# A change to a kernel

A Trainium2 kernel in Tile for eight cores. Each change is traced through the code before it is run; then its result is given, and at the end why.

## The inputs

From the reference program:

~~~python
D_MODEL = 1024
BATCH = 1
SEQ = 1024
DEPTH = 2
N_META = 16
BLOCK = 128
WINDOW = 128
A_HEADS = 8
A_KV_HEADS = 2
A_HEAD_DIM = 64
A_WIDTH = A_HEADS * A_HEAD_DIM
B_HEADS = 8
B_NOPE_DIM = 64
B_ROPE_DIM = 32
B_V_DIM = 64
B_WIDTH = B_HEADS * B_V_DIM
Q_LORA_RANK = 256
KV_LORA_RANK = 128
MIX_WIDTH = A_WIDTH + B_WIDTH
IN_SIZES = (A_WIDTH, A_KV_HEADS * A_HEAD_DIM, A_KV_HEADS * A_HEAD_DIM, A_WIDTH,
            Q_LORA_RANK, KV_LORA_RANK, B_ROPE_DIM, B_WIDTH)
IN_WIDTH = 2 * A_WIDTH + 2 * A_KV_HEADS * A_HEAD_DIM + Q_LORA_RANK + KV_LORA_RANK + B_ROPE_DIM + B_WIDTH
N_BUCKETS = 32
MAX_DISTANCE = 128
ROPE_THETA = 10000.0
EPS = 1e-6
kernel_name = "hymba_swa_mla_hybrid_encoder"
_drawn_inputs = setup_float32
def setup_float32(seed: int = 0) -> dict:
    key = jax.random.key(0)
    ks = jax.random.split(key, 16)
    f32 = jnp.float32
    nrm = lambda k, s, sc: jax.random.normal(k, s, f32) * sc
    gain = lambda k, s: 1.0 + 0.1 * jax.random.normal(k, s, f32)
    return {
        "x": nrm(ks[0], (BATCH, SEQ, D_MODEL), 1.0),
        "meta_tokens": nrm(ks[1], (N_META, D_MODEL), 1.0),
        "rel_bias_table": nrm(ks[2], (N_BUCKETS, A_HEADS), 0.5),
        "norm_in": gain(ks[3], (DEPTH, D_MODEL)),
        "w_in": nrm(ks[4], (DEPTH, D_MODEL, IN_WIDTH), D_MODEL ** -0.5),
        "sink_a": nrm(ks[5], (DEPTH, A_HEADS), 0.5),
        "norm_q_lat": gain(ks[6], (DEPTH, Q_LORA_RANK)),
        "w_uq": nrm(ks[7], (DEPTH, Q_LORA_RANK, B_HEADS * (B_NOPE_DIM + B_ROPE_DIM)), Q_LORA_RANK ** -0.5),
        "norm_kv_lat": gain(ks[8], (DEPTH, KV_LORA_RANK)),
        "w_ukv": nrm(ks[9], (DEPTH, KV_LORA_RANK, B_HEADS * (B_NOPE_DIM + B_V_DIM)), KV_LORA_RANK ** -0.5),
        "norm_out_a": gain(ks[10], (DEPTH, A_WIDTH)),
        "norm_out_b": gain(ks[11], (DEPTH, B_WIDTH)),
        "w_out": nrm(ks[12], (DEPTH, MIX_WIDTH, D_MODEL), MIX_WIDTH ** -0.5),
        "norm_final": gain(ks[13], (D_MODEL,)),
    }
def setup_float32(seed=0):
    import zlib
    import numpy as np
    out = dict(_drawn_inputs(seed))
    spreads = {}
    factors = {'sink_a': 8.0}
    for name, (base, spread) in spreads.items():
        noise = np.random.default_rng([zlib.crc32(name.encode()), seed]).standard_normal(out[name].shape)
        drawn = base * np.exp(spread * noise) if base else spread * noise
        out[name] = __import__('jax').numpy.asarray(drawn.astype(out[name].dtype))
    for name, factor in factors.items():
        out[name] = (out[name] * factor).astype(out[name].dtype)
    return out
def setup_inputs():
    return {k: jnp.asarray(v).astype(jnp.bfloat16) for k, v in setup_float32(0).items()}
~~~

## The kernel

This version passes the check below. Parts that the changes do not touch are left out, as marked.

~~~python
import numpy as np
import ml_dtypes
import concourse.bass as bass
from concourse import mybir
BF = mybir.dt.bfloat16
F32 = mybir.dt.float32
I32 = mybir.dt.int32
ET = mybir.EngineType
AF = mybir.ActivationFunctionType
OP = mybir.AluOpType
AX = mybir.AxisListType
ALL = [list(range(8))]
EPS = 1e-6
CORES = ("core_a", "core_b", "hbm")
NEG = -30000.0
SEG2 = 400
SEG3 = SEG2 + 511
NVEC = SEG3 + 256
BUCKET_STARTS = [0, 1, 2, 3, 4, 5, 6, 7, 8, 12, 16, 23, 32, 46, 64, 91]
def input_shard_spec():
    return {
        "x": (None, CORES, None),
        "meta_tokens": (CORES, None),
        "w_uq": (None, None, CORES),
        "w_ukv": (None, None, CORES),
    }
def _bucket(rel):
    n = abs(rel)
    b = max(i for i, s in enumerate(BUCKET_STARTS) if n >= s)
    return b + (16 if rel > 0 else 0)
def _onehot():
    m = np.zeros((33, NVEC), np.float32)
    for x in range(SEG2):
        m[_bucket(x - SEG2), x] = 1.0
    for x in range(511):
        rel = x - 255
        if abs(rel) <= 128:
            m[_bucket(rel), SEG2 + x] = 1.0
        else:
            m[32, SEG2 + x] = 1.0
    m[32, SEG3:] = 1.0
    return m.astype(ml_dtypes.bfloat16)
def _perms():
    m = np.zeros((128, 264), np.float32)
    m[:, 0:128] = np.eye(128)
    m[:, 128:256] = np.fliplr(np.eye(128))
    for p in range(8):
        m[p, 256 + (p ^ 1)] = 1.0
    return m.astype(ml_dtypes.bfloat16)
def _rope(scale):
    half = 16
    freqs = (10000.0 ** (-np.arange(half, dtype=np.float32) / half)).astype(np.float32)
    pos = np.zeros((8, 130), np.float32)
    for r in range(8):
        pos[r, :128] = 16 + 128 * r + np.arange(128)
        pos[r, 128:] = 2 * r + np.arange(2)
    ang = pos.reshape(1, -1) * freqs[:, None]
    c, s = np.cos(ang), np.sin(ang)
    return (np.concatenate([c, c, -s, s], 0) * scale).astype(np.float32)
class Op:
    def __init__(self, ways, deps, new, use, at, tail):
        self.ways, self.deps, self.new, self.use, self.at, self.tail = ways, list(deps), new, use, at, tail
        self.end = None
class Order:
    BUFS = {"pa": 4, "ps": 3, "pv": 1}
    def __init__(self, alloc):
        self.alloc, self.ops, self.tiles, self.users = alloc, [], {}, {}
        self.queue = {t: [] for t in self.BUFS}
    def op(self, eng, dur, fn, deps=(), new=None, use=(), at=0, tail=0, alt=None):
        o = Op([(eng, dur, fn)] + ([alt] if alt else []), deps, new, use, at, tail)
        self.ops.append(o)
        for k in tuple(use) + ((new[0],) if new else ()):
            self.users.setdefault(k, []).append(o)
        return o
    def emit(self, o, way, end=0.0):
        if o.new:
            self.tiles[o.new[0]] = self.alloc(o.new[1])
            self.queue[o.new[1]].append(o.new[0])
        way[2]()
        o.eng, o.end = way[0], end
    def now(self, *ops):
        for o in ops:
            self.emit(o, o.ways[0])
    @staticmethod
    def lat(a, b):
        return 200 if a == "PE" and b != "PE" else 0 if a == b == "PE" else 130
    def run(self):
        todo = [o for o in self.ops if o.end is None]
        prio = {}
        after = {}
        for o in self.ops:
            for d in o.deps:
                after.setdefault(d, []).append(o)
        def rank(o):
            if o not in prio:
                prio[o] = o.ways[0][1] + max([o.tail] + [rank(n) + self.lat(o.ways[0][0], n.ways[0][0]) for n in after.get(o, ())])
            return prio[o]
        for o in todo:
            rank(o)
        free = {"PE": 0, "ACT": 0, "DVE": 0, "POOL": 0}
        while todo:
            best = []
            for o in todo:
                if any(d.end is None for d in o.deps):
                    continue
                prev = []
                if o.new:
                    q = self.queue[o.new[1]]
                    nb = self.BUFS[o.new[1]]
                    if len(q) >= nb:
                        prev = self.users[q[-nb]]
                        if any(u.end is None for u in prev):
                            continue
                for w in o.ways:
                    t = max([free[w[0]], o.at] + [d.end + self.lat(d.eng, w[0]) for d in list(o.deps) + prev])
                    best.append((t, t + w[1], o, w))
            first = min(b[0] for b in best)
            t, end, o, w = max((b for b in best if b[0] <= first + 60), key=lambda b: (prio[b[2]], -b[1]))
            alt = min((b for b in best if b[2] is o), key=lambda b: b[1])
            t, end, o, w = alt
            self.emit(o, w, end)
            free[w[0]] = end
            todo.remove(o)
        return max(free.values())
def kernel(tc, ins, outs):
    nc = tc.nc
    out = outs[0]
    from contextlib import ExitStack
    with ExitStack() as ctx:
        cst = ctx.enter_context(tc.sbuf_pool(name="cst", bufs=1))
        wk = ctx.enter_context(tc.sbuf_pool(name="wk", bufs=2))
        w1 = ctx.enter_context(tc.sbuf_pool(name="w1", bufs=1))
        wop = ctx.enter_context(tc.sbuf_pool(name="wop", bufs=2))
        wcp = ctx.enter_context(tc.sbuf_pool(name="wcp", bufs=4))
        sm = ctx.enter_context(tc.sbuf_pool(name="sm", bufs=4))
        psp = ctx.enter_context(tc.psum_pool(name="psp", bufs=2))
        drp = ctx.enter_context(tc.tile_pool(name="drp", bufs=1, space=bass.MemoryType.DRAM))
        ctx.enter_context(tc.manual_schedule())
        def PS(tag):
            return psp.tile([128, 512], F32, name=tag, tag=tag, bufs={"pa": 4, "ps": 3, "pv": 1}[tag])
        nc.scalar.preload_act_table_set("natural_log_exp_and_others")
        def open_layer():
            b = {}
            b["GK"] = w1.tile([128, 8, 130], BF, name="GK", tag="GK")
            b["GQ"] = w1.tile([128, 8, 260], BF, name="GQ", tag="GQ")
            b["KA"] = KA0
            b["YR"] = w1.tile([128, 8, 64], BF, name="YR", tag="YR")
            b["YBm"] = w1.tile([64, 8, 2], BF, name="YBm", tag="YBm")
            cm = tc.collective(replica_groups=ALL, shared_outs=[b["GK"][:], b["GQ"][:], b["KA"][64:128], KV[:, 1:9], b["YR"][:], b["YBm"][:]], sems=5)
            b["cm"] = cm
            b["cc"] = cm.__enter__()
            return b
        KV = cst.tile([128, 10, 260], BF, name="KV")
        KA0 = cst.tile([128, 8, 130], BF, name="KA0")
        bufs0 = open_layer()
        pid_g = nc.gpsimd.partition_id()
        ident_d = nc.inline_tensor(_perms(), name="ident_c")
        oneh_d = nc.inline_tensor(_onehot(), name="onehot_c")
        ropeq_d = nc.inline_tensor(_rope(96.0 ** -0.5), name="ropeq_c")
        ropek_d = nc.inline_tensor(_rope(1.0), name="ropek_c")
        cid = cst.tile([128, 264], BF, name="cid")
        nc.sync.dma_start(out=cid[:], in_=ident_d[:, :])
        ident, flip, swap2 = cid[:, 0:128], cid[:, 128:256], cid[:, 256:264]
        gr = cst.tile([16, 128], BF, name="gr")
        nc.sync.dma_start(out=gr[:], in_=ins["norm_in"].rearrange("l (k p) -> (l k) p", p=128))
        x_sb = cst.tile([128, 1024], BF, name="x_sb")
        nc.sync.dma_start(out=x_sb[:], in_=ins["x"][0])
        m_sb = cst.tile([2, 1024], BF, name="m_sb")
        nc.sync.dma_start(out=m_sb[:], in_=ins["meta_tokens"][:, :])
        wA, wB, wC, wD, wE, wO = {}, {}, {}, {}, {}, {}
        dmas = {}
        eng = nc.sync
        def load_a(l):
            w = ins["w_in"][l].rearrange("(k p) c -> p k c", p=128)
            wA[l] = cst.tile([128, 8, 448], BF, name=f"wA{l}")
            dmas["A", l] = [eng.dma_start(out=wA[l][:, 0:4, 0:416], in_=w[:, 0:4, 1280:1696]),
                            eng.dma_start(out=wA[l][:, 4:8, 0:416], in_=w[:, 4:8, 1280:1696])]
        def swap_a(l):
            e = nc.vector if l == 0 else nc.gpsimd
            e.tensor_copy(wA[l][:, :, 416:432], wA[l][:, :, 400:416])
            e.tensor_copy(wA[l][:, :, 432:448], wA[l][:, :, 384:400])
        def load_x(l, store, key, c0, c1, nm):
            w = ins["w_in"][l].rearrange("(k p) c -> p k c", p=128)
            store[l] = (cst.tile([128, 8, c1 - c0], BF, name=f"{nm}{l}") if key == "B" else
                        wcp.tile([128, 8, 512], BF, name=f"{nm}{l}", tag="wcde"))
            dmas[key, l] = [eng.dma_start(out=store[l][:, 0:4], in_=w[:, 0:4, c0:c1]),
                            eng.dma_start(out=store[l][:, 4:8], in_=w[:, 4:8, c0:c1])]
        def load_o(l):
            w = ins["w_out"][l].rearrange("(e p) d -> p e d", p=128)
            wO[l] = wop.tile([128, 8, 1024], BF, name=f"wO{l}", tag="wO")
            dmas["O", l] = [eng.dma_start(out=wO[l][:, 2 * i:2 * i + 2], in_=w[:, 2 * i:2 * i + 2]) for i in range(4)]
        def after(insts, other):
            for i in insts:
                tc.add_manual_dep(i.ins, other.ins.name,
                                  mybir.DependencyInfo(mybir.DependencyClass.Sync, mybir.DependencyReason.DATA),
                                  reason="keep the DMA queues clear for an exchange")
        load_a(0)
        pid_s = nc.sync.partition_id()
        ropek = cst.tile([128, 130], F32, name="ropek")
        nc.sync.dma_start(out=ropek[64:128, :], in_=ropek_d[:, bass.ds(pid_s * 130, 130)])
        load_x(0, wB, "B", 512, 768, "wB")
        wuq, wukv = {}, {}
        wuq_raw = cst.tile([128, 2, 2, 96], BF, name="wuq_raw")
        wukv_raw = cst.tile([128, 2, 128], BF, name="wukv_raw")
        nc.sync.dma_start(out=wukv_raw[:], in_=ins["w_ukv"].rearrange("l p c -> p l c"))
        nc.sync.dma_start(out=wuq_raw[:], in_=ins["w_uq"].rearrange("l (k p) c -> p l k c", p=128))
        ropeq = cst.tile([128, 8, 130], F32, name="ropeq")
        nc.sync.dma_start(out=ropeq[64:128], in_=ropeq_d[:, :].rearrange("p (r t) -> p r t", r=8))
        oneh = w1.tile([33, NVEC], BF, name="oneh", tag="ez")
        nc.sync.dma_start(out=oneh[:], in_=oneh_d[:, :])
        load_x(0, wC, "C", 0, 512, "wC")
        gr2 = cst.tile([22, 128], BF, name="gr2")
        for nm, r0, r1 in (("norm_q_lat", 0, 4), ("norm_kv_lat", 4, 6), ("norm_out_a", 6, 14), ("norm_out_b", 14, 22)):
            nc.gpsimd.dma_start(out=gr2[r0:r1, :], in_=ins[nm].rearrange("l (k p) -> (l k) p", p=128))
        tab = cst.tile([33, 8], BF, name="tab")
        nc.vector.memset(tab[32:33, :], NEG)
        nc.gpsimd.dma_start(out=tab[0:32, :], in_=ins["rel_bias_table"][:, :])
        snk_b = cst.tile([128, 2, 8], BF, name="snk_b")
        snkm_b = cst.tile([8, 2, 2], BF, name="snkm_b")
# ... lines 220 to 224 left out
        ones = cst.tile([128, 128], BF, name="ones")
        twos = cst.tile([128, 128], BF, name="twos")
        nc.vector.memset(ones[:], 1.0)
        warm = cst.tile([128, 512], BF, name="warm")
        nc.vector.memset(warm[:], 0.5)
        def warm_up(n, tag="pv"):
            ps = PS(tag)
            for _ in range(n):
                nc.tensor.matmul(ps[:, :], lhsT=ones[:], rhs=warm[:], start=True, stop=True)
        warm_up(7)
        nc.vector.memset(twos[:], 2.0)
        gin_t = cst.tile([128, 16], F32, name="gin_t")
# ... lines 237 to 240 left out
        h0 = cst.tile([128, 8, 130], F32, name="h0")
        u0 = wk.tile([128, 8, 130], BF, name="u", tag="u")
        sq0 = w1.tile([128, 8, 130], BF, name="sq", tag="sq")
# ... lines 244 to 261 left out
        KMt = cst.tile([128, 128], BF, name="KMt")
        nc.gpsimd.memset(KMt[:], 0.0)
        VA = cst.tile([128, 9, 128], BF, name="VA")
        kband = cst.tile([128, 402], BF, name="kband")
        nc.gpsimd.memset(kband[:, 400:402], 0.0)
        QM = cst.tile([128, 2, 8], BF, name="QM")
        QA = cst.tile([128, 8, 130], BF, name="QA")
        nc.gpsimd.memset(QA[64:128, 0:4], 0.0)
        nc.gpsimd.memset(QA[0:64, 4:8], 0.0)
        km = cst.tile([128, 146], BF, name="km")
        nc.gpsimd.memset(km[:, 144:146], 0.0)
        swap_a(0)
        lim = cst.tile([1, 1], F32, name="lim")
# ... lines 275 to 278 left out
        gall = cst.tile([128, 22], F32, name="gall")
        gam = cst.tile([128, 2, 8], BF, name="gam")
        def small_weights():
            g2 = PS("pa")
            nc.tensor.matmul(g2[:, 0:22], lhsT=gr2[:], rhs=ident[0:22, 0:22], start=True, stop=True)
            nc.scalar.copy(gall[:], g2[:, 0:22])
            for l in range(2):
                wuq[l] = cst.tile([128, 2, 128], BF, name=f"wuq{l}")
                wukv[l] = cst.tile([128, 128], BF, name=f"wukv{l}")
            scale_weights(0)
        def scale_weights(l):
            gq_ = gall[:, 0:4].rearrange("p (l k) -> p l k", l=2)
            nc.gpsimd.tensor_scalar_mul(wukv[l][:], wukv_raw[:, l], gall[:, 4 + l:5 + l])
            for k in range(2):
                nc.gpsimd.tensor_scalar_mul(wuq[l][:, k, 0:96], wuq_raw[:, l, k, :], gq_[:, l, k:k + 1])
            nc.gpsimd.tensor_copy(wuq[l][:, :, 96:112], wuq[l][:, :, 80:96])
            nc.gpsimd.tensor_copy(wuq[l][:, :, 112:128], wuq[l][:, :, 64:80])
            if l == 0:
                return
            for part in range(2):
                nc.gpsimd.tensor_copy(gam[:, :, part * 4:part * 4 + 4],
                                      gall[:, 6 + part * 8:14 + part * 8].rearrange("p (l k) -> p l k", l=2))
        bias = cst.tile([128, 8, 402], BF, name="bias")
        biasm = cst.tile([8, 2, 146], BF, name="biasm")
        def bias_vec():
            vec_d = drp.tile([8, NVEC], BF, name="vec_d")
            vec = w1.tile([8, NVEC], BF, name="vec", tag="P")
            for i, c0 in enumerate(range(0, NVEC, 512)):
                c1 = min(NVEC, c0 + 512)
                ps = PS("pa")
                nc.tensor.matmul(ps[0:8, 0:c1 - c0], lhsT=tab[:], rhs=oneh[:, c0:c1], start=True, stop=True)
                (nc.scalar.copy if i == 0 else nc.vector.tensor_copy)(vec[:, c0:c1], ps[0:8, 0:c1 - c0])
            return vec_d, vec
        def bias_tables(vec_d, vec):
            d = [nc.sync.dma_start(out=vec_d[:], in_=vec[:])]
            vt = vec_d[:, :].tensor
            def toep(off, np_, width):
                return bass.AP(vt, off, [[1, np_], [NVEC, 8], [1, width]])
            off_prev = (pid_s == 0) * (SEG3 - SEG2) + SEG2
            off_next = (pid_s == 7) * (SEG3 - SEG2 - 256) + (SEG2 + 256)
            off_meta = (SEG2 - 143) - ((pid_s >= 1) + (pid_s >= 2)) * 128
            nc.sync.dma_start(out=bias[:, :, 16:144], in_=toep(off_prev, 128, 128))
            nc.sync.dma_start(out=bias[:, :, 144:272], in_=toep(SEG2 + 128, 128, 128))
            nc.sync.dma_start(out=bias[:, :, 272:400], in_=toep(off_next, 128, 128))
            nc.sync.dma_start(out=bias[:, :, 0:16], in_=toep(off_meta, 128, 16))
            for hh in range(4):
                off = (SEG2 + 254 + hh * NVEC) - pid_s * 2
                nc.sync.dma_start(out=biasm[hh * 2:hh * 2 + 2, :, 0:144], in_=bass.AP(vt, off, [[1, 2], [4 * NVEC, 2], [1, 144]]))
            return d
        def rsq(out_ap, in_ap, scale, tmp, eps=EPS):
            nc.scalar.activation(tmp, in_ap, AF.Ln, bias=eps, scale=scale)
            nc.scalar.activation(out_ap, tmp, AF.Exp, scale=-0.5)
        def layer(l, u, sq, last, b):
            T = 128 if last else 130
            cc, GK, GQ, KA, YR, YBm = b["cc"], b["GK"], b["GQ"], b["KA"], b["YR"], b["YBm"]
            s1, s2, s3, s4, s5 = cc.sems
            psC = PS("pa")
            for j in range(3):
# ... lines 337 to 339 left out
            csq = wk.tile([128, 3, 130], BF, name="csq", tag="csq")
# ... lines 341 to 344 left out
            r = wk.tile([128, 130], F32, name="r", tag="r")
            tmp = wk.tile([128, 130], F32, name="tmp", tag="tmp")
            rsq(r[:], psM[:, 0:130], 1.0 / 1024, tmp[:])
            ee = wk.tile([128, 130], F32, name="ee", tag="ee")
# ... lines 349 to 356 left out
            csr = wk.tile([128, 130], F32, name="csr", tag="csr")
            v = w1.tile([128, 2, 130], F32, name="v", tag="v")
            f = w1.tile([128, 2, 130], F32, name="f", tag="f")
            krt = wk.tile([128, 130], F32, name="krt", tag="krt")
            kr = wk.tile([128, 130], BF, name="kr", tag="kr")
            r8 = wk.tile([128, 130], F32, name="r8", tag="r8")
# ... lines 363 to 368 left out
            mine = w1.tile([128, 3, 130], BF, name="mine", tag="mine")
            nc.vector.tensor_tensor(mine[:, 2], psC[:, 260:390], f[:, 1], op=OP.mult)
            nc.vector.tensor_tensor(kr[96:128], krt[64:96], krt[96:128], op=OP.add)
            inc1 = cc.remote_dma_broadcast_einops(GK[:], mine[:, 2], remote_sem=s1, repeat="R p f -> S p R f")
            inc1 += cc.remote_dma_broadcast_einops(KA[64:128], kr[64:128, :], remote_sem=s1, repeat="R p f -> S p R f")
            sent = nc.vector.tensor_tensor(mine[:, 0:2], psC[:, 0:260].rearrange("p (a t) -> p a t", t=130),
                                           f[:, 0:1, :].broadcast_to([128, 2, 130]), op=OP.mult)
            inc5 = cc.remote_dma_broadcast_einops(GQ[:], mine[:, 0:2].rearrange("p a t -> p (a t)"), remote_sem=s5,
                                                  repeat="R p f -> S p R f")
            if l == 0:
                small_weights()
# ... lines 380 to 384 left out
            mine2 = w1.tile([128, 2, 130], BF, name="mine2", tag="mine2")
            nc.vector.tensor_tensor(mine2[:], psK[:, 0:260].rearrange("p (a t) -> p a t", t=130),
                                    r[:].unsqueeze(1).broadcast_to([128, 2, 130]), op=OP.mult)
            inc2 = cc.remote_dma_broadcast_einops(KV[:, 1:9], mine2[:].rearrange("p a t -> p (a t)"), remote_sem=s2,
                                                  repeat="R p f -> S p R f")
            if l == 0:
                after(bias_tables(*bias_vec()), sent)
# ... lines 392 to 395 left out
            QB = w1.tile([128, 8, 130], BF, name="QB", tag="QB")
            qm = w1.tile([128, 16], BF, name="qm", tag="qm")
            nmx = w1.tile([128, 8], F32, name="nmx", tag="nmx")
            cc.wait_inc(s1, inc1, acquire=[GK[:], KA[64:128]])
            for g0 in (0, 2):
                ps = PS("pa")
# ... lines 402 to 411 left out
            YG = w1.tile([128, 8, T], BF, name="YG", tag="YG")
            ysq = w1.tile([128, 8, T], BF, name="ysq", tag="ysq")
            ry = w1.tile([128, 2, T], F32, name="ry", tag="ry")
            tmy = w1.tile([128, 2, T], F32, name="tmy", tag="tmy")
            z = w1.tile([128, 8, T], BF, name="z", tag="z")
            ez = w1.tile([128, 8, T], F32, name="ez", tag="ez")
            gate = w1.tile([128, 8, T], BF, name="gate", tag="gate")
# ... lines 419 to 426 left out
                    def mm(j, key=key, g0=g0):
                        c = (g0 + j) % 4 * 128
                        for k in range(8):
                            nc.tensor.matmul(tile[key][:, j * T:(j + 1) * T], lhsT=wt[:, k, c:c + 128], rhs=u[:, k, 0:T],
                                             start=(k == 0), stop=(k == 7))
# ... lines 432 to 448 left out
            gm = w1.tile([128, 16], BF, name="gm", tag="gm")
            nc.gpsimd.tensor_copy(gm[:].rearrange("p (a t) -> p a t", t=2), GK[:, :, 128:130])
            grp = ((0, 3), (3, 6), (6, 8))
            def prep_k(i):
                s0, s1_ = grp[i]
                n = s1_ - s0
                ps = PS("ps")
                nc.tensor.matmul(ps[:, 0:n * 130], lhsT=wukv[l][:], rhs=GK[:, s0:s1_, :], start=True, stop=True)
                nc.scalar.copy(KA[0:64, s0:s1_, :], ps[0:64, 0:n * 130].rearrange("p (a t) -> p a t", t=130))
            def prep_q(i):
                s0, s1_ = grp[i]
                n = s1_ - s0
                ps = PS("ps")
                for k in range(2):
                    nc.tensor.matmul(ps[:, 0:n * 130], lhsT=wuq[l][:, k, :], rhs=GQ[:, s0:s1_, k * 130:(k + 1) * 130],
                                     start=(k == 0), stop=(k == 1))
                p3 = ps[:, 0:n * 130].rearrange("p (a t) -> p a t", t=130)
                nc.vector.tensor_tensor(QB[64:128, s0:s1_, :], p3[64:128], ropeq[64:128, s0:s1_, :], op=OP.mult)
                nc.scalar.activation(QB[0:64, s0:s1_, :], p3[0:64], AF.Copy, scale=96.0 ** -0.5)
            def prep_v():
                ps = PS("pa")
                for s in range(8):
                    nc.tensor.matmul(ps[:, s * 64:(s + 1) * 64], lhsT=GK[:, s, 0:128], rhs=wukv[l][:, 64:128], start=True, stop=True)
                nc.scalar.copy(VA[:, 0:8, 0:64], ps[:, 0:512].rearrange("p (a t) -> p a t", t=64))
                ps = PS("pa")
                nc.tensor.matmul(ps[0:16, 0:64], lhsT=gm[:], rhs=wukv[l][:, 64:128], start=True, stop=True)
                nc.scalar.copy(VA[0:16, 8, 0:64], ps[0:16, 0:64])
            sqb = w1.tile([128, 2, 1040], BF, name="sqb", tag="sqb")
            nrm = {}
            def norms(i, np_):
                if not nrm:
                    nrm["ps"] = PS("pv")
                for c in range(10):
                    nc.tensor.matmul(nrm["ps"][0:104, i * 10 + c:i * 10 + c + 1], lhsT=sqb[0:np_, i, c * 104:(c + 1) * 104],
                                     rhs=ones[0:np_, 0:1], start=True, stop=True)
            def squares_k():
                kf = KA[0:96].rearrange("p a t -> p (a t)")
                nc.vector.tensor_tensor(sqb[0:96, 0], kf, kf, op=OP.mult)
            def squares_q():
                qf = QB[:].rearrange("p a t -> p (a t)")
                nc.vector.tensor_tensor(sqb[:, 1, 0:780], qf[:, 0:780], qf[:, 0:780], op=OP.mult)
                nc.scalar.activation(sqb[:, 1, 780:1040], qf[:, 780:1040], AF.Square)
            def largest():
                mx = wk.tile([104, 2], BF, name="mx", tag="mx")
                nc.vector.tensor_reduce(mx[:], nrm["ps"][0:104, 0:20].rearrange("p (a t) -> p a t", a=2), axis=AX.X, op=OP.max)
                ps = PS("pv")
                for i in range(2):
                    nc.tensor.matmul(ps[0:1, i * 104:(i + 1) * 104], lhsT=mx[:, i:i + 1], rhs=ident[0:104, 0:104], start=True, stop=True)
                big = sm.tile([1, 2], F32, name="big", tag="big")
                nc.vector.tensor_reduce(big[:], ps[0:1, 0:208].rearrange("p (a t) -> p a t", a=2), axis=AX.X, op=OP.max)
                flag = sm.tile([1, 1], I32, name="flag", tag="flag")
                nc.vector.scalar_tensor_tensor(flag[:], big[:, 0:1], big[:, 1:2], lim[:], op0=OP.mult, op1=OP.is_gt)
                return flag
            def band():
                cc.wait_inc(s2, inc2, acquire=[KV[:, 1:9]])
                vband = w1.tile([128, 400], BF, name="vband", tag="vband")
                for dst, o in ((kband, 0), (vband, 130)):
# ... lines 506 to 509 left out
                if not last:
                    vm = w1.tile([128, 144], BF, name="vm", tag="vm")
# ... lines 512 to 517 left out
            def meta_cols():
                nc.gpsimd.tensor_copy(KMt[:, 0:16].rearrange("p (a t) -> p a t", t=2), KA[:, :, 128:130])
                if not last:
                    nc.gpsimd.tensor_copy(qm[:].rearrange("p (a t) -> p a t", t=2), QB[:, :, 128:130])
            YN = w1.tile([128, 8, 64], BF, name="YN", tag="YN")
            YTm = w1.tile([64, 8, 2], BF, name="YTm", tag="YTm")
            PTs = {}
            def latent():
                Vs, Fs, Es = {}, [], {}
                for c in range(4):
                    for p in range(5):
# ... lines 529 to 531 left out
                        def s_(c=c, js=js, key=key):
                            for i, j in enumerate(js):
                                kk = KA[:, j, 0:128] if j < 8 else KMt[:, :]
                                nc.tensor.matmul(tile[key][:, i * 256:(i + 1) * 256], lhsT=kk, rhs=QB[:, 2 * c:2 * c + 2, 0:128],
                                                 start=True, stop=True)
                        def e_(c=c, p=p, js=js, n=n, key=key):
                            if p == 0:
                                PTs[c] = wk.tile([128, 9, 256], BF, name="PT", tag="PT")
                            nc.scalar.activation(PTs[c][:, js[0]:js[0] + n, :], tile[key][:, 0:n * 256].rearrange("p (a t) -> p a t", t=256),
                                                 AF.Exp)
                        def v_(c=c, js=js):
                            for j in js:
                                for i in range(2):
                                    nc.tensor.matmul(tile[f"v{c}"][:, i * 65:i * 65 + 65], lhsT=PTs[c][:, j, i * 128:(i + 1) * 128],
                                                     rhs=VA[:, j, 0:65], start=(j == 0 and i == 0), stop=(j == 8), skip_group_check=True)
# ... lines 547 to 551 left out
                    def f_(c=c):
                        p3 = tile[f"v{c}"][:, 0:130].rearrange("p (a t) -> p a t", t=65)
                        rc = wk.tile([128, 2], F32, name="rc", tag="rc")
                        nc.vector.reciprocal(rc[:], p3[:, :, 64])
                        sch.fin = nc.vector.tensor_tensor(YN[:, 2 * c:2 * c + 2, :], p3[:, :, 0:64],
                                                          rc[:].unsqueeze(2).broadcast_to([128, 2, 64]), op=OP.mult)
                    Fs.append(op("DVE", 410, f_, deps=[Vs[c, 4]], use=(f"v{c}",), tail=2500))
            def b_meta():
                PTq = w1.tile([128, 9, 16], BF, name="PTq", tag="PTq")
                rq = sm.tile([64, 16], F32, name="rq", tag="rq")
                def m1():
                    for j in range(9):
                        kk = KA[:, j, 0:128] if j < 8 else KMt[:, :]
                        nc.tensor.matmul(tile["bm"][:, j * 16:(j + 1) * 16], lhsT=kk, rhs=qm[:], start=True, stop=True)
                def m2():
                    for j in range(9):
                        nc.tensor.matmul(tile["bo"][:, 0:16], lhsT=VA[:, j, :], rhs=PTq[:, j, :], start=(j == 0), stop=(j == 8))
# ... lines 569 to 576 left out
            YA = w1.tile([128, 4, 130], BF, name="YA", tag="YA")
            P = w1.tile([128, 8, 402], BF, name="P", tag="P")
            den = w1.tile([128, 8], F32, name="den", tag="den")
            rden = w1.tile([128, 8], F32, name="rden", tag="rden")
            V2 = w1.tile([100, 4, 2, 2, 64], BF, name="V2", tag="V2")
            def both(fn):
                return fn(nc.vector.tensor_copy), fn(nc.scalar.copy)
            def window():
                def vals():
                    for i in range(4):
                        nc.tensor.matmul(tile["av"][0:100, i * 128:(i + 1) * 128], lhsT=vband[:, i * 100:(i + 1) * 100], rhs=ident,
                                         start=True, stop=True)
# ... lines 589 to 593 left out
                for kv in range(2):
# ... lines 595 to 598 left out
                        def lg(h=h, key=key):
                            ps = tile[key]
                            nc.tensor.matmul(ps[:, 0:401], lhsT=QA[:, h, 0:128], rhs=kband[:, 0:401], start=True, stop=False)
                            nc.tensor.matmul(ps[:, 0:401], lhsT=flip, rhs=bias[:, h, 0:401], start=False, stop=True)
# ... lines 603 to 608 left out
                    dg = wk.tile([128, 4, 128], BF, name="dg", tag="dg")
                    PTA = wk.tile([100, 4, 4, 128], BF, name="PTA", tag="PTA")
# ... lines 611 to 614 left out
                    for hh in range(4):
                        h, key = kv * 4 + hh, f"t{kv * 4 + hh}"
                        def tr(h=h, hh=hh, key=key, dg=dg):
                            for i in range(4):
                                nc.tensor.matmul(tile[key][0:100, i * 128:(i + 1) * 128], lhsT=P[:, h, i * 100:(i + 1) * 100], rhs=dg[:, hh, :],
                                                 start=True, stop=True)
                        to = op("PE", 264, tr, deps=[dgo], new=(key, "pa"))
                        d, a = both(lambda cp, hh=hh, key=key, PTA=PTA: lambda: cp(
                            PTA[:, :, hh, :], tile[key][0:100, :].rearrange("p (a t) -> p a t", t=128)))
                        cps.append(op("DVE", 598, d, deps=[to], use=(key,), alt=("ACT", 478, a)))
                    def pv(kv=kv, PTA=PTA):
                        for i in range(4):
                            nc.tensor.matmul(tile[f"p{kv}"][:, :], lhsT=V2[:, i, kv].rearrange("p a b -> p (a b)"),
                                             rhs=PTA[:, i].rearrange("p a t -> p (a t)"), start=(i == 0), stop=(i == 3))
# ... lines 629 to 636 left out
            def a_meta():
                VM = w1.tile([72, 2, 2, 2, 64], BF, name="VM", tag="VM")
                nmm = sm.tile([8, 2], F32, name="nmm", tag="nmm")
                dm = sm.tile([8, 2], F32, name="dm", tag="dm")
                Pm = wk.tile([8, 2, 146], BF, name="Pm", tag="Pm")
                dgm = wk.tile([8, 2, 8], BF, name="dgm", tag="dgm")
                PTm = wk.tile([72, 2, 2, 8], BF, name="PTm", tag="PTm")
                def vals():
                    for i in range(2):
                        nc.tensor.matmul(tile["mv"][0:72, i * 128:(i + 1) * 128], lhsT=vm[:, i * 72:(i + 1) * 72], rhs=ident, start=True, stop=True)
                def lg():
                    for kv in range(2):
                        o = slice(kv * 146, kv * 146 + 145)
                        nc.tensor.matmul(tile["ml"][0:8, o], lhsT=QM[:, kv, :], rhs=km[:, 0:145], start=True, stop=False)
                        nc.tensor.matmul(tile["ml"][0:8, o], lhsT=swap2[0:8, :], rhs=biasm[:, kv, 0:145], start=False, stop=True)
                def ex():
                    for kv in range(2):
                        nc.scalar.activation(Pm[:, kv, 0:145], tile["ml"][0:8, kv * 146:kv * 146 + 145], AF.Exp, bias=nmm[:, kv:kv + 1],
                                             accum_out=dm[:, kv:kv + 1])
                def dg_():
                    nc.vector.reciprocal(dm[:], dm[:])
                    for kv in range(2):
                        nc.vector.tensor_scalar_mul(dgm[:, kv, :], ident[0:8, 0:8], dm[:, kv:kv + 1])
                def tr():
                    for kv in range(2):
                        for i in range(2):
                            o = (kv * 2 + i) * 8
                            nc.tensor.matmul(tile["mt"][0:72, o:o + 8], lhsT=Pm[:, kv, i * 72:(i + 1) * 72], rhs=dgm[:, kv, :], start=True, stop=True)
                def pv():
                    for kv in range(2):
                        for i in range(2):
                            nc.tensor.matmul(tile["mp"][:, kv * 8:kv * 8 + 8], lhsT=VM[:, i, kv].rearrange("p a b -> p (a b)"), rhs=PTm[:, kv, i, :],
                                             start=(i == 0), stop=(i == 1))
                def ya():
                    for kv in range(2):
                        for par in range(2):
                            pr = slice(par * 64, par * 64 + 64)
                            nc.vector.tensor_copy(YA[pr, kv * 2:kv * 2 + 2, 128:130],
                                                  tile["mp"][pr, kv * 8:kv * 8 + 8].rearrange("p (a e t) -> p a e t", e=2, t=2)[:, :, par, :])
# ... lines 676 to 681 left out
                    nmm[:], tile["ml"][0:8, 0:292].rearrange("p (a t) -> p a t", t=146)[:, :, 0:145], axis=AX.X, op=OP.max, negate=True),
                    deps=[l1], use=("ml",))
                l3 = op("ACT", 716, ex, deps=[l2], use=("ml",))
                l4 = op("DVE", 420, dg_, deps=[l3])
                l5 = op("PE", 100, tr, deps=[l4], new=("mt", "pa"))
                l6 = op("DVE", 98, lambda: nc.vector.tensor_copy(PTm[:], tile["mt"][0:72, 0:32].rearrange("p (a b c) -> p a b c", a=2, b=2)),
                        deps=[l5], use=("mt",))
                l7 = op("PE", 100, pv, deps=[l6, v3], new=("mp", "pa"))
                return [op("DVE", 276, ya, deps=[l7], use=("mp",))]
            def a_norm(ys, gated):
                Y = YA[:, :, 0:T]
                def nm():
                    for i in range(4):
                        nc.tensor.matmul(tile["an"][:, 0:T], lhsT=ones[:], rhs=ysq[:, i, :], start=(i == 0), stop=(i == 3))
                o1 = op("DVE", 340, lambda: nc.vector.tensor_tensor(ysq[:, 0:4, :], Y, Y, op=OP.mult), deps=ys)
                o2 = op("DVE", 340, lambda: nc.vector.tensor_tensor(YG[:, 0:4, :], Y, gate[:, 0:4], op=OP.mult), deps=ys + [gated])
                o3 = op("PE", 268, nm, deps=[o1], new=("an", "pa"))
                o4 = op("ACT", 160, lambda: nc.scalar.activation(tmy[:, 0, :], tile["an"][:, 0:T], AF.Ln, bias=EPS, scale=1.0 / 512),
                        deps=[o3], use=("an",))
                o5 = op("ACT", 202, lambda: nc.scalar.activation(ry[:, 0, :], tmy[:, 0, :], AF.Exp, scale=-0.5), deps=[o4])
                op("DVE", 610, lambda: nc.vector.tensor_tensor(YG[:, 0:4, :], YG[:, 0:4, :], ry[:, 0:1, :].broadcast_to([128, 4, T]), op=OP.mult),
                   deps=[o2, o5])
            mm0, z0, rest0 = gates(0, 0 if last else 2500)
            mm1, z1, rest1 = gates(1, 0 if last else 5500)
            for i in range(3):
                prep_k(i)
            prep_v()
            squares_k()
            if last:
                sch.now(*mm0[0:3])
            else:
                warm_up(3, "pa")
                norms(0, 96)
            cc.wait_inc(s5, inc5, acquire=[GQ[:]])
            for i in range(3):
                prep_q(i)
            squares_q()
            meta_cols()
            vband, vm = band()
            if last:
                sch.now(z0[0], mm0[3], z0[1], *rest0[0:3])
                norms(0, 96)
                norms(1, 128)
                sch.now(mm1[0])
                flag = largest()
                sch.now(*rest0[3:5], mm1[1], mm1[2])
            else:
                warm_up(4, "pa")
                norms(1, 128)
                flag = largest()
                warm_up(4, "pa")
                scale_weights(1)
            unsafe = nc.values_load(flag[0:1, 0:1], engines=(ET.PE, ET.Activation, ET.DVE))
            with tc.If(unsafe != 0):
                nc.vector.tensor_tensor(QB[64:96], QB[64:96], QB[96:128], op=OP.add)
                nc.vector.memset(QB[96:128], 0.0)
                nc.vector.memset(KA[96:128], 0.0)
                nc.vector.memset(KA[96:97], 1.0)
                nc.vector.memset(KMt[96:128, 0:16], 0.0)
                nc.vector.memset(KMt[96:97, 0:16], 1.0)
                if not last:
                    nc.vector.tensor_tensor(qm[64:96], qm[64:96], qm[96:128], op=OP.add)
                    nc.vector.memset(qm[96:128], 0.0)
                mxa = w1.tile([128, 3], F32, name="mxa", tag="mxa")
                nm = w1.tile([128, 1], BF, name="nm", tag="nm")
                for t in range(8 if last else 9):
                    nq = 128 if t < 8 else 16
                    q, row = (QB[0:96, t, 0:128], QB[96:97, t, 0:128]) if t < 8 else (qm[0:96], qm[96:97])
                    for i in range(3):
                        ps = PS("ps")
                        n = 512 if i < 2 else 16
                        kk = KA[0:96, 4 * i:4 * i + 4, 0:128] if i < 2 else KMt[0:96, 0:16]
                        nc.tensor.matmul(ps[0:nq, 0:n], lhsT=q, rhs=kk, start=True, stop=True)
                        nc.vector.reduce_max(mxa[0:nq, i:i + 1], ps[0:nq, 0:n], axis=AX.X)
                    nc.vector.tensor_reduce(nm[0:nq], mxa[0:nq, :], axis=AX.X, op=OP.max, negate=True)
                    ps = PS("ps")
                    nc.tensor.matmul(ps[:, 0:nq], lhsT=nm[0:nq].broadcast_to([nq, 128]), rhs=ident[0:nq, 0:nq], start=True, stop=True)
                    nc.scalar.copy(row, ps[96:97, 0:nq])
            latent()
            if not last:
                b_meta()
            ys = window()
            if not last:
                ys += a_meta()
            a_norm(ys, rest0[5])
            sch.run()
            fin = sch.fin
            if not last:
                inc4 = cc.remote_dma_broadcast_einops(YBm[:], YTm[:], remote_sem=s4, rearrange="R p S t -> S p R t")
            inc3 = cc.remote_dma_broadcast_einops(YR[:], YN[:], remote_sem=s3, rearrange="R p S f -> S p R f")
            if l == 0:
                load_a(1)
                load_x(1, wB, "B", 512, 768, "wB")
                load_x(1, wC, "C", 0, 512, "wC")
                load_x(1, wD, "D", 768, 1280, "wD")
                load_x(1, wE, "E", 1696, 2208, "wE")
            else:
                load_o(1)
                after(dmas["O", 1], sent)
            if not last:
                cc.wait_inc(s4, inc4, acquire=[YBm[:]])
            cc.wait_inc(s3, inc3, acquire=[YR[:]])
            b["cm"].__exit__(None, None, None)
            def norm_b():
                ssq = sm.tile([128, 2], F32, name="ssq", tag="ssq")
                junk2 = wk.tile([128, 256], BF, name="junk2", tag="junk2")
                nc.scalar.activation(ysq[:, 4:6, 0:128], YR[:, 0:4].rearrange("p (a e) f -> p a (e f)", e=2), AF.Square, accum_out=ssq[:, 0:1])
                half = YR[:, 4:8].rearrange("p a f -> p (a f)")
                nc.vector.scalar_tensor_tensor(junk2[:], half, 1.0, half,
                                               op0=OP.mult, op1=OP.mult, accum_out=ssq[:, 1:2])
                here = nc.vector.tensor_scalar(ssq[:, 1:2], ssq[:, 1:2], 1.0 / 512, EPS, op0=OP.mult, op1=OP.add)
                if not last:
                    after(dmas["D", 1], here)
                rsq(ssq[:, 0:1], ssq[:, 0:1], 1.0 / 512, ssq[:, 0:1], eps=ssq[:, 1:2])
                dgb = wk.tile([128, 128], BF, name="dgb", tag="dgb")
                nc.vector.tensor_scalar_mul(dgb[:], ident, ssq[:, 0:1])
                warm_up(2, "pa")
                ps = PS("pa")
                for i in range(4):
                    nc.tensor.matmul(ps[:, i * 128:(i + 1) * 128], lhsT=YR[:, 2 * i:2 * i + 2, :].rearrange("p a f -> p (a f)"), rhs=dgb[:],
                                     start=True, stop=True)
                if not last:
                    norm_bm()
                warm_up(3, "pa")
                nc.vector.tensor_tensor(YG[:, 4:8, 0:128], ps[:, :].rearrange("p (a t) -> p a t", t=128), gate[:, 4:8, 0:128], op=OP.mult)
            if not last:
                YBx = w1.tile([128, 4, 2], BF, name="YBx", tag="YBx")
                for par_ in range(2):
                    nc.gpsimd.tensor_copy(YBx[par_ * 64:par_ * 64 + 64], YBm[:].rearrange("p (a e) t -> p a e t", e=2)[:, :, par_, :])
            def norm_bm():
                sq_, n = ysq[:, 4:8, 128:130], 2
                nc.vector.tensor_tensor(sq_, YBx[:], YBx[:], op=OP.mult)
                nc.vector.tensor_tensor(YG[:, 4:8, 128:130], YBx[:], gate[:, 4:8, 128:130], op=OP.mult)
                ps = PS("pa")
                for i in range(4):
                    nc.tensor.matmul(ps[:, 0:n], lhsT=ones[:], rhs=sq_[:, i, :], start=(i == 0), stop=(i == 3))
                rsq(ry[:, 1, 128:130], ps[:, 0:n], 1.0 / 512, tmy[:, 1, 128:130])
                nc.vector.tensor_tensor(YG[:, 4:8, 128:130], YG[:, 4:8, 128:130], ry[:, 1:2, 128:130].broadcast_to([128, 4, n]), op=OP.mult)
            return YG, norm_b
        YG, norm_b = layer(0, u0, sq0, False, bufs0)
        u1 = wk.tile([128, 8, 130], BF, name="u", tag="u")
        sq1 = w1.tile([128, 8, 130], BF, name="sq", tag="sq")
        hb = cst.tile([128, 8, 128], BF, name="hb")
        swap_a(1)
        pso = [PS("ps") for _ in range(3)]
        def out0(mt, lhsT, rhs, c0, n, **kw):
            o = mt % 3 * 130 + c0
            nc.tensor.matmul(pso[mt // 3][:, o:o + n], lhsT=lhsT, rhs=rhs, skip_group_check=True, **kw)
        for mt in range(8):
            cs = slice(mt * 128, (mt + 1) * 128)
            out0(mt, x_sb[:, cs], ident, 0, 128, start=(mt % 3 == 0), stop=False)
            out0(mt, m_sb[0:2, cs], ident[0:2, 0:2], 128, 2, start=False, stop=False)
        for mt in range(8):
            for e in range(4):
                out0(mt, wO[0][:, e, mt * 128:(mt + 1) * 128], YG[:, e, :], 0, 130, start=False, stop=False)
        norm_b()
        for b in range(3):
            ms = slice(3 * b, min(8, 3 * b + 3))
            for mt in range(ms.start, ms.stop):
                for e in range(4, 8):
                    out0(mt, wO[0][:, e, mt * 128:(mt + 1) * 128], YG[:, e, :], 0, 130, start=False, stop=(e == 7))
            n = ms.stop - ms.start
            p3 = pso[b][:, 0:n * 130].rearrange("p (a t) -> p a t", t=130)
            nc.vector.tensor_tensor(u1[:, ms, :], p3, gin[:, 1, ms].unsqueeze(2).broadcast_to([128, n, 130]), op=OP.mult)
            nc.scalar.activation(sq1[:, ms, :], p3, AF.Square)
        for b in range(3):
            ms = slice(3 * b, min(8, 3 * b + 3))
            p3 = pso[b][:, 0:(ms.stop - ms.start) * 130].rearrange("p (a t) -> p a t", t=130)
            nc.vector.tensor_copy(hb[:, ms, :], p3[:, :, 0:128])
        bufs1 = open_layer()
        YG, norm_b = layer(1, u1, sq1, True, bufs1)
        gfin = w1.tile([128, 1024], BF, name="gfin", tag="ez")
        gf = ins["norm_final"][:]
        nc.sync.dma_start(out=gfin[:], in_=bass.AP(gf.tensor, gf.offset, [[0, 128], [1, 1024]]))
        pf = [PS("ps"), PS("ps")]
        sq2 = cst.tile([128, 2], F32, name="sq2")
        junk = w1.tile([128, 512], BF, name="junk", tag="VM")
        for hf in range(2):
            for k in range(4):
                nc.tensor.matmul(pf[hf][:, k * 128:(k + 1) * 128], lhsT=hb[:, hf * 4 + k, :], rhs=ident, start=(k == 0), stop=False,
                                 skip_group_check=True)
            for e in range(4):
                nc.tensor.matmul(pf[hf][:, :], lhsT=YG[:, e, :], rhs=wO[1][:, e, hf * 512:(hf + 1) * 512], start=False, stop=False,
                                 skip_group_check=True)
        norm_b()
        for hf in range(2):
            for e in range(4, 8):
                nc.tensor.matmul(pf[hf][:, :], lhsT=YG[:, e, :], rhs=wO[1][:, e, hf * 512:(hf + 1) * 512], start=False, stop=(e == 7),
                                 skip_group_check=True)
            nc.scalar.activation(junk[:], pf[hf][:, :], AF.Square, accum_out=sq2[:, hf:hf + 1])
        rf = cst.tile([128, 1], F32, name="rf")
        nc.vector.tensor_tensor(rf[:], sq2[:, 0:1], sq2[:, 1:2], op=OP.add)
        rsq(rf[:], rf[:], 1.0 / 1024, rf[:])
        of = w1.tile([128, 1024], BF, name="of", tag="P")
        for hf in range(2):
            nc.vector.scalar_tensor_tensor(of[:, hf * 512:(hf + 1) * 512], pf[hf][:, :], rf[:, 0:1], gfin[:, hf * 512:(hf + 1) * 512],
                                           op0=OP.mult, op1=OP.mult)
        FO = wop.tile([128, 8, 1024], BF, name="FO", tag="wO")
        with tc.collective(replica_groups=ALL, shared_outs=[FO[:]], sems=1) as cc:
            (s4,) = cc.sems
            inc = cc.remote_dma_broadcast_einops(FO[:], of[:], remote_sem=s4, repeat="R p f -> S p R f")
            cc.wait_inc(s4, inc, acquire=[FO[:]])
        for i in range(2):
            nc.sync.dma_start(
                out=out[0, i * 512:(i + 1) * 512, :].rearrange("(r p) f -> p r f", p=128), in_=FO[:, 4 * i:4 * i + 4, :])
~~~

## The check

Each version is built for the chip and then run in the instruction-level simulator with its race detector on. The run must end, and the outputs must be finite and agree with the reference within bounds. A version can fail by a data race, a semaphore race, a deadlock, NaN or inf, wrong values, a read of memory that it has not written, or a refusal by the build. The simulator fills memory that was never written with NaN and refuses most reads of bytes that still belong to an earlier tile. Tile gives a tile its slot at its first write; tiles of one tag take their slots in the order in which the code first writes them, while other ready work may be reordered; a deadlock over slots is found when the kernel is built.

## Change 1, to the kernel above

~~~diff
--- before.py
+++ after.py
@@ -2,6 +2,7 @@
 import ml_dtypes
 import concourse.bass as bass
 from concourse import mybir
+from concourse.replica_groups import get_cc_xor_peer_info
 BF = mybir.dt.bfloat16
 F32 = mybir.dt.float32
 I32 = mybir.dt.int32
@@ -879,8 +880,14 @@
         FO = wop.tile([128, 8, 1024], BF, name="FO", tag="wO")
         with tc.collective(replica_groups=ALL, shared_outs=[FO[:]], sems=1) as cc:
             (s4,) = cc.sems
-            inc = cc.remote_dma_broadcast_einops(FO[:], of[:], remote_sem=s4, repeat="R p f -> S p R f")
-            cc.wait_inc(s4, inc, acquire=[FO[:]])
+            for arm in tc.SwitchCoreId([ET.Pool], n=256):
+                rank, base = arm.logical % 8, arm.logical - arm.logical % 8
+                to = get_cc_xor_peer_info(arm.logical, rank, node_id_4=arm.node_id_4)
+                cc.remote_dma(FO[:, rank, :], of[:], remote_sem=s4, pid=to.peer_pid, routing_id=to.peer_routing_id,
+                              dma_engine_mask=to.peer_dma_mask)
+                if rank == 0:
+                    inc = sum(get_cc_xor_peer_info(base + i, i, node_id_4=arm.node_id_4).peer_dma_mask.bit_count() for i in range(8))
+                    cc.wait_inc(s4, inc, acquire=[FO[:]])
         for i in range(2):
             nc.sync.dma_start(
                 out=out[0, i * 512:(i + 1) * 512, :].rearrange("(r p) f -> p r f", p=128), in_=FO[:, 4 * i:4 * i + 4, :])
~~~

### Trace

1. Hunks in order.
 - Hunk 1 imports `get_cc_xor_peer_info`. It touches no memory.
 - Hunk 2 replaces one broadcast of `of` into `FO` plus one wait on `s4`. The replacement is a `SwitchCoreId` over the Pool engine with an arm per core id. It touches `FO` (tag `wO`, 2 bufs), `of` (tag `P`), and `s4` (one semaphore). The two output DMAs after the block are unchanged.

2. Destination of each send. An arm with `arm.logical = base + rank` calls `get_cc_xor_peer_info(arm.logical, rank, ...)`.
 - For base 0: logical 0 gives 0 xor 0 = 0, logical 1 gives 1 xor 1 = 0, logical 5 gives 5 xor 5 = 0, and logical 7 gives 7 xor 7 = 0.
 - For base 8: logical 13 has rank 5, and 13 xor 5 = 8, which is that base.
 - So every core of a group sends to the rank-0 core of its own group, and to no other core.

3. Slices. Each arm writes `FO[:, rank, :]`, which is 128 partitions by 1024 bf16. `of` is `[128, 1024]` bf16, so the shapes agree. On rank 0, ranks 0, 1, ..., 7 fill slices 0 to 7. The eight slices are disjoint and cover 8 x 1024 elements, the whole tile. Rank 0's layout matches what the output DMAs read, `"(r p) f -> p r f"` with 4 ranks each.

4. Could the count on `s4` be wrong? `inc` sums `peer_dma_mask.bit_count()` over `i` from 0 to 7, taking the info of sender `base + i` with xor `i`. Those are the same arguments with which each of the eight sends takes its mask. If a remote DMA raises the semaphore once per engine in its mask, the sum is the total arriving at rank 0. The exact amount per DMA is not printed, but both sides use one function. No mismatch shows. On ranks 1 to 7 nothing arrives at `s4` and nothing waits on it, so no wait is left hanging there.

5. Is the source ready? `of` is written in two halves by `nc.vector.scalar_tensor_tensor(of[:, hf * 512:...` before the block. Every arm reads the same tile `of[:]`, so the dependency that the broadcast had remains in each arm. The operand is SBUF, as is the destination, and a DMA may touch both.

6. Who writes `FO` on ranks 1 to 7? Before the change, `repeat="R p f -> S p R f"` sent each core's `of` to all eight cores, and every core ran `cc.wait_inc(s4, inc, acquire=[FO[:]])`. After the change, the wait and its acquire sit under `if rank == 0:`. By step 2 the only destination core is rank 0. Rank 3, for example, names `FO[:, 3, :]`, but with `pid=to.peer_pid` of rank 0; its own `FO` receives zero bytes.

7. Who reads `FO` on ranks 1 to 7? The lines after the collective are outside the switch: `nc.sync.dma_start(out=out[0, i * 512:(i + 1) * 512, :]..., in_=FO[:, 4 * i:4 * i + 4, :])` for `i` 0 and 1. All eight cores run both. On rank 3, both DMAs read 128 x 4 x 1024 bf16 from a tile that nothing wrote there.

8. What do those bytes hold? Pool `wop` has `bufs=2` for tag `wO`. The tiles of the tag are `wO0`, `wO1`, then `FO`. The third takes the slot of `wO0`, whose last readers are the `out0` matmuls of layer 0. So on ranks 1 to 7 the slot still holds layer 0's `w_out`: finite weights that belong to an earlier tile. That is not NaN fill, so a NaN is not the first symptom. The check refuses a read of such bytes.

9. Could the tile system's bookkeeping hide this? The one program traces all arms, and the arms name `FO` as a destination, with the rank-0 acquire as well. That may satisfy the build about slot assignment. It does not move a byte into the seven other cores. If the ownership test were lenient, their `out` would receive `w_out` values in all 1024 rows, which are finite and wrong. Only a check that looks solely at rank 0's output and has no ownership refusal would let the version through.

10. Rank 0's own order. The Pool wait on `s4` with `acquire=[FO[:]]` stands before the output DMAs, and these depend on `FO`. The Trainium skill's DMA page says that a DMA's data have landed only when its full completion increment has arrived; the sum over eight senders waits for all. Rank 0 looks right. Peer slot readiness is covered by `shared_outs=[FO[:]]` on entry, as before.

11. Weighing. Left-out parts of `latent`, `window` and the others do not touch this tail. The fault of steps 6 to 8 is certain on ranks 1 to 7 on every schedule: the output DMA reads `FO` with no writer on that core. Wrong values on those cores rank second, since the refusal of the read comes before any comparison. The forecast is a read of another tile's bytes, with a residual chance that only rank 0 counts.

Verdict before the run: it reads memory that it has not written, or goes out of bounds (chance of passing: 20 in 100).

### Result

The version read memory that it had not written, or went out of bounds.

~~~text
concourse.bass_interp.WorkerFailure: Worker process crashed during simulation: 2 (exit code 1), 3 (exit code 1), 4 (exit code 1), 5 (exit code 1), 6 (exit code 1)
Worker 2 raised RuntimeError: Attempt to read data for sbuf tensor FO_2086 (id: 184) accessed memory that's potentially conflicting with
- wO0_383 (line 191, id: 65)
(The other workers' errors are in this exception's `raised`, and on stderr.)
~~~

## Why change 1 failed

Another version passed the same check. Against the failing version:

~~~diff
--- before.py
+++ after.py
@@ -888,6 +888,7 @@
                 if rank == 0:
                     inc = sum(get_cc_xor_peer_info(base + i, i, node_id_4=arm.node_id_4).peer_dma_mask.bit_count() for i in range(8))
                     cc.wait_inc(s4, inc, acquire=[FO[:]])
-        for i in range(2):
-            nc.sync.dma_start(
-                out=out[0, i * 512:(i + 1) * 512, :].rearrange("(r p) f -> p r f", p=128), in_=FO[:, 4 * i:4 * i + 4, :])
+        with tc.If(pid_s == 0):
+            for i in range(2):
+                nc.sync.dma_start(
+                    out=out[0, i * 512:(i + 1) * 512, :].rearrange("(r p) f -> p r f", p=128), in_=FO[:, 4 * i:4 * i + 4, :])
~~~

The fault is a read of bytes that nothing filled on seven cores. Each arm sends to `get_cc_xor_peer_info(arm.logical, rank, ...)`: logical 5 with rank 5 gives 0, 13 gives 8, always the rank-0 core. The old `repeat="R p f -> S p R f"` push had filled every core's `FO`; now only rank 0's receives data. The two `nc.sync.dma_start(... in_=FO[:, 4 * i:4 * i + 4, :])` stay outside the switch, so every core reads `FO`.

Tag `wO` has two bufs, so `FO`, after `wO0` and `wO1`, takes the slot of `wO0`. The message names that pair, `FO_2086` against `wO0_383`; workers 2 to 6 are listed as crashed and 1 is not. Workers 7 and 8 are not listed either, though by the code they make the same read; the message does not say why. The semaphore gives no shelter: a dependent after the join waits for the largest count over the arms, the others are padded up to it, and padding brings no bytes.

The deciding rule, that bytes of an earlier tile may not be read, comes from the message and the stated check. The repair's `with tc.If(pid_s == 0):` confines the reads to the filled core. That cures the stale read but leaves the other cores' `out` unwritten, which the check accepted.

By the code, a chip would copy stale `w_out` weights into `out` on seven cores (not run); whether anyone uses those copies is not printed.

The trace in hindsight. Steps 6 to 8 decided it: no data arrives on ranks 1 to 7, both output DMAs run there, and the slot is `wO0`'s, as the message confirms.

Step 10 is false in "The Pool wait on `s4`": `cc.wait_inc` here executes nothing; it makes the later readers of `FO` wait.

Step 4 is false in "nothing waits on it" for ranks 1 to 7: the output DMAs after the join wait for the largest count, and the join pads those arms.

Step 2's xor of ids rested on the function's name, and step 4's equal counts on unseen code; the failure fits the first, and the repaired version's pass supports both. Step 9's doubt is settled: the ownership test refused the read, and the repaired version passes with core 0's output alone.

To carry over. When a broadcast to all cores becomes a gather to one, check that every later read of the gathered tile is confined to the receiving core; a declared or padded semaphore count does not fill the others' tile.
